# A change to a kernel

A Trainium2 kernel in raw Bass. Each change is traced through the code before it is run; then its result is given, and at the end why.

## The inputs

From the reference program:

~~~python
D_MODEL = 1024
BATCH = 1
SEQ = 512
DEPTH = 1
DEC_BATCH = 8
DEC_SEQ = 4
PAST_LEN = 4096
PAGE_SIZE = 128
D_RNN = D_MODEL
N_LRU_BLOCKS = 16
LRU_BLOCK = D_RNN // N_LRU_BLOCKS
LRU_CONV_W = 4
LRU_C = 8.0
D_CONV = D_MODEL
CONF_CONV_W = 31
N_EXPERTS = 16
N_GROUPS = 4
EXPERTS_PER_GROUP = N_EXPERTS // N_GROUPS
TOP_K = 2
D_EXPERT = D_MODEL // 2
N_IN = 2 * D_RNN + 2 * D_CONV + 2 * D_MODEL
SPLITS = [D_RNN, 2 * D_RNN, 2 * D_RNN + D_CONV, 2 * D_RNN + 2 * D_CONV, 2 * D_RNN + 2 * D_CONV + D_MODEL]
RMS_EPS = 1e-6
LN_EPS = 1e-5
kernel_name = 'hawk_conformer_moe_adaln_step'
~~~

The reference program's inputs, by name, type and shape:

~~~text
x_prompt: float32 [1, 512, 1024]
x_sample: float32 [8, 4, 1024]
state_lru_h: float32 [1, 8, 1024]
state_lru_conv: float32 [1, 8, 3, 1024]
state_conf_conv: float32 [1, 8, 30, 1024]
c_prompt: float32 [1, 1024]
c_sample: float32 [8, 1024]
w_ada: float32 [1, 1024, 6144]
b_ada: float32 [1, 6144]
g_mix: float32 [1, 1024]
g_ffn: float32 [1, 1024]
w_in: float32 [1, 1024, 6144]
b_in: float32 [1, 6144]
lru_conv_w: float32 [1, 4, 1024]
lru_conv_b: float32 [1, 1024]
lru_wa: float32 [1, 16, 64, 64]
lru_ba: float32 [1, 1024]
lru_wx: float32 [1, 16, 64, 64]
lru_bx: float32 [1, 1024]
lru_lambda: float32 [1, 1024]
w_lru_o: float32 [1, 1024, 1024]
conf_conv_w: float32 [1, 31, 1024]
conf_conv_b: float32 [1, 1024]
conf_ln_g: float32 [1, 1024]
conf_ln_b: float32 [1, 1024]
w_conf_o: float32 [1, 1024, 1024]
w_out: float32 [1, 1024, 1024]
w_router: float32 [1024, 16]
b_router: float32 [16]
w_gate: float32 [1, 16, 1024, 512]
w_up: float32 [1, 16, 1024, 512]
w_down: float32 [1, 16, 512, 1024]
g_final: float32 [1024]
~~~

## The kernel

This version passes the check below. Parts that the changes do not touch are left out, as marked.

~~~python
from contextlib import ExitStack
import concourse.bass as bass
from concourse import mybir
F32 = mybir.dt.float32
BF16 = mybir.dt.bfloat16
I32 = mybir.dt.int32
ALU = mybir.AluOpType
ACT = mybir.ActivationFunctionType
AX = mybir.AxisListType.X
P = 128
D = 1024
KC = D // P
TP = 512
NS, TS = 8, 4
TSAMP = NS * TS
T = TP + TSAMP
HALF = T // 2
NSEQ = 1 + NS
TILES = [P, P, P, P, TSAMP]
NT = len(TILES)
GC = 4
GW = GC * P
W3, W30 = 3, 30
NE, NG, EG = 16, 4, 4
DE = D // 2
CAP = P
MORE = (T - 1) // P
AHEAD = 3
MAX_OVER = 2 * T * 4 // (4 * P + 1)
RMS_EPS, LN_EPS = 1e-6, 1e-5
assert MORE == 4
R_LCONV, R_H0, R_CW, R_LW = 0, 24, 32, 63
R_CB, R_LNG, R_LNB, R_BA, R_BX, R_LAM, R_GMIX, R_LB, R_BIN = 67, 68, 69, 70, 71, 72, 73, 74, 75
NVEC = 81
G_U, G_GATE, G_CA, G_CB, G_BL, G_BC = 0, 2, 4, 6, 8, 10
def weight_stream():
    s = [("ada", g) for g in range(4)]
    s += [("in", g) for g in (G_CA, G_CB, G_CA + 1, G_CB + 1, G_U, G_U + 1)]
    s += [("ada", g) for g in range(4, 12)]
    s += [("in", G_GATE), ("in", G_GATE + 1)]
    s += [("in", G_BC), ("co", 0), ("in", G_BC + 1), ("co", 1)]
    s += [("in", G_BL), ("lo", 0), ("in", G_BL + 1), ("lo", 1)]
    s += [("wo", 0), ("wo", 1)]
    return s
def build(nc, a):
    stream = weight_stream()
    NSTREAM = len(stream)
    RING = 3
    assert NSTREAM % RING == 0
    with ExitStack() as ctx:
        def sb(name, shape, dt=F32):
            return ctx.enter_context(nc.sbuf_tensor(name, shape, dt))
        def sem(name):
            return ctx.enter_context(nc.semaphore(name))
# ... lines 55 to 57 left out
        region_d = sb("region_d", [P, 8704])
        region_e = sb("region_e", [P, 2176])
        def carve(region, at, dims):
            n = 1
            for d in dims:
                n *= d
            v = region[:, at:at + n]
            if len(dims) == 2:
                return v.rearrange("p (a b) -> p a b", a=dims[0])
            if len(dims) == 3:
                return v.rearrange("p (a b c) -> p a b c", a=dims[0], b=dims[1])
            return v
        wslot = [carve(ring_a, s * KC * GW, (KC, GW)) for s in range(RING)]
        xt = carve(region_c, 0, (NT, D))
        mod1 = carve(region_c, 5120, (4 * GW,))
        mod2 = carve(region_c, KC * T, (8 * GW,))
        dc = carve(region_c, 0, (KC, T))
# ... lines 75 to 78 left out
        glu = carve(region_b, 4352, (KC, W30 + T))
# ... lines 80 to 102 left out
        act_g = carve(region_d, 3 * D, (DE,))
        act_t = carve(region_d, 3 * D + DE, (DE // P, P))
        yb = carve(region_d, 4 * D, (2, D))
        gt2_bc = carve(region_d, 6 * D, (2, D))
        last_h = carve(region_d, 0, (D,))
        prod = carve(region_e, 0, (TS, NS, 31))
        bg = carve(region_e, 0, (GC, T))
        u_s = region_e[:, 1728:2176].rearrange("p (k s t) -> p k s t", k=KC, s=NS)
        gffn_bc = carve(region_e, 0, (D,))
        gfin_bc = carve(region_e, D, (D,))
        ya = carve(ring_a, 0, (2, D))
        yc = carve(ring_a, 2 * D, (2, D))
        yo = carve(ring_a, 4 * D, (2, D))
# ... lines 116 to 118 left out
        wu = [carve(r, 4096, (KC, DE)) for r in regs]
        wd = [carve(r, 8192, (DE // P, D)) for r in regs]
        ident = sb("ident", [P, P])
        ones = sb("ones", [P, P])
        tri = sb("tri", [P, P])
        rt = sb("rt", [P, KC, NVEC])
        sct = sb("sct", [P, KC, NSEQ])
        gate_w = [sb("wa_bd", [P, KC, P]), sb("wx_bd", [P, KC, P])]
        hlast = sb("hlast", [P, KC, 1 + TSAMP])
        modt = sb("modt", [P, 2 * KC, NSEQ])
        amod = sb("amod", [P, KC, NSEQ])
        sp4 = sb("sp4", [P, KC])
        spt = sb("spt", [P, 4, KC])
# ... lines 132 to 147 left out
        ps = ctx.enter_context(nc.psum_tensor("ps", [P, 8, 512], F32))
        mod_scr = nc.dram_tensor("mod_scr", (NSEQ, 6 * D), F32, kind="Internal").ap()
        hf_scr = nc.dram_tensor("hf_scr", (T, D), F32, kind="Internal").ap()
        y_scr = nc.dram_tensor("y_scr", ((NE + MAX_OVER) * CAP, D), F32, kind="Internal").ap()
# ... lines 152 to 171 left out
        ovt_f = sb("ovt_f", [P, 3, MAX_OVER])
        ovt = sb("ovt", [P, 1 + MAX_OVER], I32)
        ov4 = sb("ov4", [P, NE])
        ovkey = sb("ovkey", [P, NT])
        w_full = [sem(f"w_full{s}") for s in range(RING)]
        ada_ps = sem("ada_ps")
        crow_in = sem("crow_in")
        vec_in = sem("vec_in")
        sconf_in = sem("sconf_in")
        bd_in = sem("bd_in")
        bd_zero = sem("bd_zero")
        x_in = sem("x_in")
        bias_in = sem("bias_in")
        bias2_in = sem("bias2_in")
        ada_act = sem("ada_act")
# ... lines 187 to 193 left out
        consts = sem("consts")
# ... lines 195 to 199 left out
        sct_ok = sem("sct_ok")
# ... lines 201 to 204 left out
        ada_ok = sem("ada_ok")
# ... lines 206 to 229 left out
        t_copied = sem("t_copied")
# ... lines 231 to 292 left out
        def cols(w, g):
            return w[0].rearrange("(k p) n -> p k n", p=P)[:, :, g * GW:(g + 1) * GW]
# ... lines 295 to 300 left out
        x_p, x_s = a["x_prompt"][0], a["x_sample"].rearrange("s t d -> (s t) d")
        def x_rows(t):
            return x_s if t == NT - 1 else x_p[t * P:(t + 1) * P, :]
        work = []
        for g in (G_CA, G_CB, G_CA + 1, G_CB + 1, G_U, G_U + 1, G_GATE, G_GATE + 1):
            work += [("in", g, m) for m in range(GC)]
            if g == G_GATE:
                work += [("mean", 0, 0)]
                work += [(x, 0, m) for m in range(GC) for x in ("r", "i")]
            if g == G_GATE + 1:
                work += [("var", 0, 0)]
        for h, w in ((0, "co"), (1, "co"), (0, "lo"), (1, "lo")):
            g = (G_BC if w == "co" else G_BL) + h
            work += [("in", g, m) for m in range(GC)] + [(w, h, m) for m in range(GC)]
            if (h, w) == (0, "co"):
                work += [(x, 1, m) for m in range(GC) for x in ("r", "i")]
        by_act = [w[0] not in ("co", "lo") for w in work]
        place = {w: n for n, w in enumerate(work)}
        def used(eng, n):
            kind, g = stream[n]
            if kind == "ada":
                eng.wait_ge(ada_ps, g + 1)
            elif kind == "wo":
                eng.wait_ge(out_ps, NT * (g + 1))
            else:
                eng.wait_ge(pairs, place[(kind, g, GC - 1)] + 1)
        def pair(n):
            return ps[:, 2 * (n % 2):2 * (n % 2) + 2, 0:HALF]
        def drained(eng, n):
            if n < 0:
                return
            if by_act[n]:
                eng.wait_ge(pair_act, sum(by_act[:n + 1]))
            else:
                eng.wait_ge(pair_dve, n + 1 - sum(by_act[:n + 1]))
        def two(v):
            return v.rearrange("p (h t) -> p h t", h=2)
        def seqs(v):
            return v.rearrange("p (s t) -> p s t", s=NS)
        class Chain:
            def __init__(self, eng, s):
                self.eng, self.s, self.n = eng, s, 0
            def do(self, ins):
                ins.then_inc(self.s, 1)
                self.n += 1
                return ins
            def wait(self):
                self.eng.wait_ge(self.s, self.n)
            def link(self, ins):
                self.do(ins)
                self.wait()
        LAST_DMAS = (1 + NS) + (1 + NS)
        block = ctx.enter_context(nc.Block())
        @block.sync
        def _(sp):
            sp.dma_start(crow[0:1, :], a["c_prompt"]).then_inc(crow_in, 16)
            sp.dma_start(crow[1:NSEQ, :], a["c_sample"]).then_inc(crow_in, 16)
            def load(n):
                if n >= RING:
                    used(sp, n - RING)
                kind, g = stream[n]
                sp.dma_start(wslot[n % RING], source[kind](g)).then_inc(w_full[n % RING], 16)
            load(0)
            sp.dma_start(mod1[0:NSEQ, :], a["b_ada"][:, 0:4 * GW].to_broadcast([NSEQ, 4 * GW]))\
              .then_inc(bias_in, 16)
            rows = [(R_LCONV, a["state_lru_conv"][0].rearrange("s j d -> (s j) d")),
                    (R_H0, a["state_lru_h"][0]), (R_CW, a["conf_conv_w"][0]), (R_LW, a["lru_conv_w"][0]),
# ... lines 368 to 398 left out
            sp.wait_ge(modt_tr, 1)
            sp.dma_start(mod2[0:1, :], a["b_ada"][:, 4 * GW:]).then_inc(bias2_in, 16)
            for n in range(10, 20):
                load(n)
            sp.wait_ge(ada_act, 8)
            sp.dma_start(mod_scr[:, 2 * D:], mod2[0:NSEQ, :]).then_inc(mod_store, 16)
            for n in range(20, 28):
                load(n)
            sp.wait_ge(mod_store, 16)
            def spread(dst, j):
                src = mod_scr[:, j * D:(j + 1) * D]
                sp.dma_start(dst[:, 0, :], src[0:1, :].to_broadcast([P, D])).then_inc(bc_in, 16)
                sp.dma_start(dst[0:TSAMP, 1, :], src[1:NSEQ, :].unsqueeze(1).to_broadcast([NS, TS, D]))\
                  .then_inc(bc_in, 16)
# ... lines 413 to 427 left out
            def load_expert(e, s, used):
                for w, src, full, q in ((wg, a["w_gate"], wg_full, gate_ps), (wu, a["w_up"], wu_full, up_ps),
                                        (wd, a["w_down"], wd_full, y_ps)):
                    if used is not None:
                        sp.wait_ge(q, used)
                    sp.dma_start(w[s], src[0, bass.ds(e, 1)].rearrange("e (k p) n -> p (e k) n", p=P))\
                      .then_inc(full[s], 16)
# ... lines 435 to 456 left out
            for t in range(NT):
                sp.wait_ge(fin_ok, t + 1)
                dst = a["yp"][0, t * P:(t + 1) * P, :] if t < NT - 1 else a["ys"].rearrange("s t d -> (s t) d")
                sp.dma_start(dst, yo[0:TILES[t], t % 2, :]).then_inc(y_out[t % 2], 16)
            sp.wait_ge(y_out[0], 16 * 3)
            sp.wait_ge(y_out[1], 16 * 2)
# ... lines 463 to 466 left out
        def _(pool):
# ... lines 468 to 470 left out
            ch.do(g.memset(tri[:, :], 0.0))
            ch.wait()
            g.affine_select(out=ident[:, :], in_=ident[:, :], compare_op=ALU.not_equal, fill=1.0,
                            base=0, pattern=[[-1, P]], channel_multiplier=1).then_inc(consts, 1)
            g.affine_select(out=tri[:, :], in_=tri[:, :], compare_op=ALU.is_ge, fill=1.0,
                            base=0, pattern=[[-1, P]], channel_multiplier=1).then_inc(consts, 1)
            g.memset(ones[:, :], 1.0).then_inc(consts, 1)
            for w in gate_w:
                g.memset(w[:, :, :], 0.0).then_inc(bd_zero, 1)
            g.memset(zero_row, 0.0).then_inc(zero_ok, 1)
            def table(dst, pattern, n, cm=0, base=0):
                r = dst.shape[0]
                ch.link(g.iota(iota_tmp[0:r, 0:n], pattern=pattern, base=base, channel_multiplier=cm))
                ch.link(g.tensor_copy(dst, iota_tmp[0:r, 0:n]))
# ... lines 485 to 496 left out
            ch.link(g.memset(valid[0:TSAMP, NT - 1:NT], 1.0))
            g.memset(eps_ln[:, :], LN_EPS).then_inc(consts, 1)
            pool.wait_ge(rt_ok, 1)
            for k in range(KC):
                g.tensor_copy(u_s[:, k, :, 0:W3], rt[:, k, R_LCONV:R_LCONV + NS * W3]
                              .rearrange("p (s j) -> p s j", j=W3)).then_inc(us_ok, 1)
            g.memset(u[:, :, 0:W3], 0.0).then_inc(us_ok, 1)
            g.memset(glu[:, :, 0:W30], 0.0).then_inc(conv_new, 1)
            def gate_glu(k):
                n = place[("in", G_CB + k // GC, k % GC)]
                pool.wait_ge(pair_act, sum(by_act[:n + 1]))
                g.tensor_tensor(glu[:, k, W30:], glu[:, k, W30:], sg[:, k % 2, :], ALU.mult).then_inc(conv_ok, 1)
            gate_glu(0)
            gate_glu(1)
# ... lines 511 to 547 left out
            def gather(e, s):
                g.indirect_dma_start(out=xg[:, s, :], out_offset=None, in_=hf_scr,
                                     in_offset=bass.IndirectOffsetOnAxis(ap=idx_i[:, e:e + 1], axis=0))\
                 .then_inc(xg_full[s], 16)
            def store(e, s):
                g.dma_start(y_scr[e * CAP:(e + 1) * CAP, :], yb[0:CAP, s, :]).then_inc(y_store[s], 16)
# ... lines 554 to 593 left out
        def _(act):
            s_ = nc.scalar
            ch = Chain(act, act_step)
            act.wait_ge(crow_in, 32)
            s_.activation(crow[0:NSEQ, :], crow[0:NSEQ, :], ACT.Silu).then_inc(csilu, 1)
            act.wait_ge(x_in, 16 * NT)
            junk1 = region_d[:, 4 * D:5 * D]
            act.wait_ge(ssq_clear, 1)
            for t in range(NT):
                n = TILES[t]
                s_.activation(junk1[0:n, :], xt[0:n, t, :], ACT.Square, accum_out=ssq[0:n, t:t + 1]).then_inc(ssq_ok, 1)
                act.wait_ge(ssq_ok, t + 1)
            act.wait_ge(sct_ok, 1)
            act.wait_ge(sp_ask, 1)
            s_.activation(spt[:, 1, :], spt[:, 0, :], ACT.Exp, scale=-1.0).then_inc(sp_exp, 1)
# ... lines 609 to 611 left out
            for t in range(NT):
                n = TILES[t]
                s_.activation(xt[0:n, t, :], xt[0:n, t, :], ACT.Copy, scale=rstd[0:n, t:t + 1]).then_inc(xn_ok, 1)
            act.wait_ge(modt_ok, 1)
            for t in range(NT - 1):
# ... lines 617 to 622 left out
            def drain(n):
                kind, g, m = work[n]
                act.wait_ge(pairs, n + 1)
                if kind == "in":
# ... lines 627 to 638 left out
                    else:
                        if m == 0 and g == G_BL + 1:
                            act.wait_ge(merged_ok, GC)
                        elif m == 0 and g != G_BC:
                            act.wait_ge(pair_dve, GC if g == G_BC + 1 else 2 * GC)
                        elif m == GC - 1 and g == G_BC:
                            act.wait_ge(xc_ok, KC)
# ... lines 646 to 658 left out
            def squares():
                act.wait_ge(cent_ok, 1)
                for k in range(KC):
                    if k >= 2:
                        act.wait_ge(sq_used, k - 1)
                    s_.activation(ln_sq[:, k % 2, :], dc[:, k, :], ACT.Square).then_inc(sq_ok, 1)
            act.wait_ge(consts, 4)
            for n in range(len(work)):
                if not by_act[n]:
                    continue
                kind, g, m = work[n]
                if (kind, g, m) == ("in", G_GATE, 0):
                    for j in range(4, 12):
                        act.wait_ge(ada_ps, j + 1)
                        s_.activation(mod2[0:NSEQ, (j - 4) * GW:(j - 3) * GW], ps[0:NSEQ, 6 + j % 2, :], ACT.Copy)\
                          .then_inc(ada_act, 1)
                    act.wait_ge(mod_store, 16)
                if (kind, g, m) == ("var", 0, 0):
                    squares()
                if (kind, g, m) == ("in", G_BC, 0):
                    act.wait_ge(ln_ok, 1)
                    for k in range(KC):
                        s_.activation(dc[:, k, :], dc[:, k, :], ACT.Silu, bias=rt[:, k, R_LNB:R_LNB + 1],
                                      scale=rt[:, k, R_LNG:R_LNG + 1]).then_inc(sn_ok, 1)
                drain(n)
                if kind == "i" and m == GC - 1:
                    act.wait_ge(sp_ok, 1)
                    act.wait_ge(pair_act, sum(by_act[:n + 1]))
                    for c in range(GC):
                        ins = s_.activation(tt[:, c, :], tt[:, c, :], ACT.Tanh,
                                            scale=sp4[:, g * GC + c:g * GC + c + 1])
                    ins.then_inc(t_ok, 1)
                if (kind, g, m) in (("in", G_GATE + 1, 1), ("in", G_BC + 1, 1)):
                    act.wait_ge(t_copied, 1 if g == G_GATE + 1 else 2)
                    s_.activation(tt[:, :, :], tt[:, :, :], ACT.Sqrt).then_inc(sqrt_ok, 1)
            def hft_half(t):
                n = TILES[t]
                act.wait_ge(hft_tr, t + 1)
                if t >= 2:
                    act.wait_ge(lg_ps, t - 1)
                s_.activation(hft[:, t % 2, 4:KC, 0:n],
                              ps[:, 5, :].rearrange("p (k c) -> p k c", k=4)[:, :, 0:n], ACT.Copy).then_inc(hft_act, 1)
            for t in range(NT):
                n = TILES[t]
# ... lines 703 to 713 left out
            def xgt_half(e):
                act.wait_ge(xgt_ps, e + 1)
                s_.activation(xgt[:, 4:KC, :], ps[:, 3, :].rearrange("p (k c) -> p k c", k=4), ACT.Copy)\
                  .then_inc(xgt_act, 1)
            def silu(e):
                act.wait_ge(gate_ps, e + 1)
                s_.activation(act_g, ps[:, 0, :], ACT.Silu).then_inc(silu_ok, 1)
            def y_half(e, s, stored=None):
                act.wait_ge(y_ps, e + 1)
                if stored is not None:
                    act.wait_ge(y_store[s], stored)
                s_.activation(yb[:, s, DE:], ps[:, 6, :], ACT.Copy).then_inc(y_act, 1)
            def turn(e):
                act.wait_ge(ht_ps, e + 1)
                s_.activation(act_t, ps[:, 4, :].rearrange("p (k c) -> p k c", k=DE // P), ACT.Copy)\
                  .then_inc(ht_ok, 1)
# ... lines 730 to 769 left out
        def _(pe):
            mm, tr = nc.tensor.matmul, nc.tensor.transpose
            pe.wait_ge(consts, 3)
            pe.wait_ge(csilu, 1)
            for k in range(KC):
# ... lines 775 to 778 left out
                ins = tr(ps[:, 5 + k // 4, (k % 4) * NVEC:(k % 4 + 1) * NVEC], vec[0:NVEC, k * P:(k + 1) * P],
                         ident[0:NVEC, 0:NVEC])
            ins.then_inc(vec_tr, 1)
            pe.wait_ge(sct_ok, 1)
            def ada(n, j):
                pe.wait_ge(w_full[n % RING], 16 * (n // RING + 1))
                bank = j % 2 if j < 4 else 6 + j % 2
                if j in (2, 3):
                    pe.wait_ge(ada_ok, j - 1)
                if j >= 6:
                    pe.wait_ge(ada_act, j - 5)
                if j >= 4:
                    mm(ps[0:NSEQ, bank, :], ones[0:1, 0:NSEQ], mod2[0:1, (j - 4) * GW:(j - 3) * GW], start=True, stop=False)
                for k in range(KC):
                    ins = mm(ps[0:NSEQ, bank, :], sct[:, k, :], wslot[n % RING][:, k, :],
                             start=(k == 0 and j < 4), stop=(k == KC - 1))
                ins.then_inc(ada_ps, 1)
            for j in range(4):
                ada(j, j)
            pe.wait_ge(sconf_in, 32)
            for b in range(4):
                if b == 0:
                    pe.wait_ge(rt_ok, 1)
                for j in range(4):
                    k, h = 2 * b + j // 2, j % 2
                    ins = tr(ps[:, 4 + b, j * 120:(j + 1) * 120], sconf[0:120, h, k * P:(k + 1) * P],
                             ident[0:120, 0:120])
                ins.then_inc(sconf_tr, 1)
            pe.wait_ge(ada_ok, 4)
            for j in range(2 * KC):
                ins = tr(ps[:, 2, j * NSEQ:(j + 1) * NSEQ], mod1[0:NSEQ, j * P:(j + 1) * P], ident[0:NSEQ, 0:NSEQ])
# ... lines 810 to 825 left out
            def chunk(n, w, m, rhs):
                for k in range(KC):
                    for h in range(2):
                        ins = mm(ps[:, 2 * (n % 2) + h, 0:HALF], w[:, k, m * P:(m + 1) * P],
                                 rhs[:, k, h * HALF:(h + 1) * HALF], start=(k == 0), stop=(k == KC - 1))
                return ins
            def rows_out(src, cols0, n, done):
                for k in range(KC):
                    ins = tr(ps[0:n, 4 + k // 4, (k % 4) * P:(k % 4 + 1) * P], src[:, k, cols0:cols0 + n], ident[:, :])
                ins.then_inc(last_tr, 1)
            rhs_of = {"in": hm, "co": dc, "lo": z}
            for n, (kind, g, m) in enumerate(work):
                if kind in rhs_of:
                    f = first_of[(kind, g)]
                    if m == 0:
                        pe.wait_ge(w_full[f % RING], 16 * (f // RING + 1))
                        if kind == "co":
                            pe.wait_ge(sn_ok, KC)
# ... lines 844 to 876 left out
                if (kind, g, m) == ("in", G_U, GC - 1):
                    pe.wait_ge(bd_in, 16 * 6)
                if (kind, g, m) == ("in", G_U + 1, GC - 1):
                    pe.wait_ge(bias2_in, 16)
                    for j in range(4, 12):
                        ada(first_of[("ada", j)], j)
                if (kind, g, m) == ("lo", 0, 0):
                    pe.wait_ge(last_sb, 2)
                    rows_out(hlast, 0, 33, 2)
            drained(pe, len(work) - 1)
            drained(pe, len(work) - 2)
            pe.wait_ge(merged_ok, KC)
            def w_out(t):
                n = TILES[t]
                for h in range(2):
                    f = first_of[("wo", h)]
                    pe.wait_ge(w_full[f % RING], 16 * (f // RING + 1))
                    j = 2 * t + h
                    if j >= 4:
                        pe.wait_ge(x1_half, j - 3)
                    for k in range(KC):
                        ins = mm(ps[0:n, j % 4, :], merged[:, k, t * P:t * P + n], wslot[f % RING][:, k, :],
                                 start=(k == 0), stop=(k == KC - 1))
                    ins.then_inc(out_ps, 1)
            def hf_turn(t):
                n = TILES[t]
                pe.wait_ge(hf_sum, t + 1)
                if t:
                    pe.wait_ge(hft_act, t)
                    pe.wait_ge(hft_dve, t)
                for k in range(KC):
                    ins = tr(ps[:, 4 + k // 4, (k % 4) * P:(k % 4) * P + n], hf[0:n, t % 2, k * P:(k + 1) * P],
                             ident[0:n, 0:n])
                ins.then_inc(hft_tr, 1)
            def logits(t):
                n = TILES[t]
                pe.wait_ge(hft_act, t + 1)
                pe.wait_ge(hft_dve, t + 1)
                for k in range(KC):
                    ins = mm(ps[0:n, 6, t * NE:(t + 1) * NE], hft[:, t % 2, k, 0:n], wr[:, k, :],
                             start=(k == 0), stop=(k == KC - 1))
                ins.then_inc(lg_ps, 1)
# ... lines 919 to 935 left out
            ins.then_inc(rank_ps, 1)
            def index(e, s, first=False):
                pe.wait_ge(mb_ok, e + 1)
                if not first:
                    pe.wait_ge(idx_cp, e)
                for t in range(NT):
                    ins = mm(ps[:, 7, 256 + 2 * s:258 + 2 * s], mb[:, s, t, :], tokid[:, t, :], start=(t == 0), stop=(t == NT - 1))
                ins.then_inc(idx_ps, 1)
            for e in range(AHEAD):
                index(e, e % 2, first=(e == 0))
            def xg_turn(e, s, n16):
                pe.wait_ge(xg_full[s], n16)
                for k in range(KC):
                    ins = tr(ps[:, 2 + k // 4, (k % 4) * P:(k % 4 + 1) * P], xg[:, s, k * P:(k + 1) * P], ident[:, :])
                ins.then_inc(xgt_ps, 1)
            def gate_up(e, s, n16):
                pe.wait_ge(xgt_act, e + 1)
                pe.wait_ge(xgt_dve, e + 1)
                for w, full, b, out_s in ((wg, wg_full, 0, gate_ps), (wu, wu_full, 1, up_ps)):
                    pe.wait_ge(full[s], n16)
                    for k in range(KC):
                        ins = mm(ps[:, b, :], xgt[:, k, :], w[s][:, k, :], start=(k == 0), stop=(k == KC - 1))
                    ins.then_inc(out_s, 1)
            def h_turn(e):
                pe.wait_ge(h_ok, e + 1)
                for k in range(DE // P):
                    ins = tr(ps[:, 4, k * P:(k + 1) * P], act_g[:, k * P:(k + 1) * P], ident[:, :])
                ins.then_inc(ht_ps, 1)
            def down(e, s, n16, before=True):
                pe.wait_ge(ht_ok, e + 1)
                pe.wait_ge(wd_full[s], n16)
                if before:
                    pe.wait_ge(y_act, e)
                    pe.wait_ge(y_dve, e)
                for k in range(DE // P):
                    for h in range(2):
                        ins = mm(ps[:, 5 + h, :], act_t[:, k, :], wd[s][:, k, h * DE:(h + 1) * DE],
                                 start=(k == 0), stop=(k == DE // P - 1))
                ins.then_inc(y_ps, 1)
            def step(e, s, pair_n, index_too=True, down_before=True, turn_next=True):
                gate_up(e, s, 16 * pair_n)
                if index_too:
                    index(e + AHEAD, 1 - s)
                if down_before:
                    down(e - 1, 1 - s, 16 * (pair_n - 1 + s))
                if turn_next:
                    xg_turn(e + 1, 1 - s, 16 * (pair_n + s))
                h_turn(e)
# ... lines 984 to 1030 left out
                pe.nop()
        @block.vector
        def _(dve):
            v = nc.vector
            ch = Chain(dve, dve_step)
            v.memset(ssq[:, :], 1.0).then_inc(ssq_clear, 1)
            dve.wait_ge(c_tr, 1)
            v.tensor_copy(sct[:, :, :], ps[:, 4, 0:KC * NSEQ].rearrange("p (k s) -> p k s", k=KC)).then_inc(sct_ok, 1)
            dve.wait_ge(vec_tr, 1)
            ch.link(v.tensor_copy(rt[:, 0:4, :], ps[:, 5, 0:4 * NVEC].rearrange("p (k r) -> p k r", k=4)))
            ch.do(v.tensor_copy(rt[:, 4:8, :], ps[:, 6, 0:4 * NVEC].rearrange("p (k r) -> p k r", k=4)))
            ch.wait()
            lam = rt[:, :, R_LAM]
            ch.link(v.tensor_scalar(spt[:, 0, :], lam, -1.0, None, ALU.mult))
            v.tensor_tensor(spt[:, 0, :], spt[:, 0, :], lam, ALU.max).then_inc(sp_ask, 1)
            v.tensor_copy(spt[:, 3, :], lam).then_inc(rt_ok, 1)
            dve.wait_ge(ssq_ok, NT)
            v.tensor_scalar(ssq[:, :], ssq[:, :], 1.0 / D, RMS_EPS, ALU.mult, ALU.add).then_inc(rms_ask, 1)
            dve.wait_ge(rms_sqrt, 1)
            def newton(n, lo, hi):
                r, q, w = rstd[0:n, lo:hi], nt1[0:n, lo:hi], ssq[0:n, lo:hi]
                ch.link(v.reciprocal(r, q))
                ch.link(v.tensor_tensor(q, r, r, ALU.mult))
                ch.link(v.tensor_tensor(q, q, w, ALU.mult))
                ch.link(v.tensor_scalar(q, q, -0.5, 1.5, ALU.mult, ALU.add))
                return v.tensor_tensor(r, r, q, ALU.mult)
# ... lines 1057 to 1065 left out
                ch.link(v.tensor_tensor(acc, acc, y2, ALU.mult))
                ch.link(v.tensor_scalar(acc, acc, 1.0 / c, None, ALU.add))
            ch.link(v.tensor_tensor(acc, acc, y_, ALU.mult))
            ch.link(v.tensor_scalar(e_, spt[:, 3, :], -1.0, 0.0, ALU.mult, ALU.max))
            ch.link(v.scalar_tensor_tensor(acc, acc, 2.0, e_, ALU.mult, ALU.add))
            v.tensor_scalar(acc, acc, 4.0, None, ALU.mult).then_inc(sp_ok, 1)
            def ada_rows(j, dst):
                dve.wait_ge(ada_ps, j + 1)
                dve.wait_ge(bias_in, 16)
                v.tensor_tensor(dst, ps[0:NSEQ, j % 2, :], dst, ALU.add).then_inc(ada_ok, 1)
            for j in range(4):
                ada_rows(j, mod1[0:NSEQ, j * GW:(j + 1) * GW])
            for b in range(4):
                dve.wait_ge(sconf_tr, b + 1)
                for k in range(2):
                    ins = v.tensor_copy(glu_s[:, 2 * b + k, :, 0:W30],
                                        ps[:, 4 + b, k * 240:(k + 1) * 240].rearrange("p (s j) -> p s j", s=NS))
                ins.then_inc(sconf_ok, 1)
# ... lines 1084 to 1096 left out
            for k in range(KC):
                dst = seqs(hm[:, k, TP:])
                src = seqs(ps[:, 4 + k // 4, (k % 4) * P:(k % 4) * P + TSAMP])
                ch.do(v.tensor_tensor(dst, src, amod[:, k, 1:].unsqueeze(2).to_broadcast([P, NS, TS]), ALU.mult))
            ch.wait()
            for k in range(KC):
                dst = seqs(hm[:, k, TP:])
                ins = v.tensor_tensor(dst, dst, modt[:, k, 1:].unsqueeze(2).to_broadcast([P, NS, TS]), ALU.add)
            ins.then_inc(hm_dve, 1)
            def conformer(k):
                dve.wait_ge(conv_ok, k + 1)
                acc = dc[:, k, 0:TP]
                ch.link(v.tensor_scalar(acc, glu[:, k, 0:TP], rt[:, k, R_CW:R_CW + 1], rt[:, k, R_CB:R_CB + 1],
                                        ALU.mult, ALU.add))
                for j in range(1, 31):
                    ch.link(v.scalar_tensor_tensor(acc, glu[:, k, j:j + TP], rt[:, k, R_CW + j:R_CW + j + 1], acc,
                                                   ALU.mult, ALU.add))
                dve.wait_ge(prod_ok, k + 1)
                out = dc[:, k, TP:].rearrange("p (s t) -> p t s", s=NS)
                v.tensor_reduce(out, prod, AX, ALU.add).then_inc(prod_used, 1)
                dve.wait_ge(prod_used, k + 1)
                v.tensor_scalar(dc[:, k, TP:], dc[:, k, TP:], rt[:, k, R_CB:R_CB + 1], None, ALU.add).then_inc(dc_ok, 1)
            def lru_conv(k):
                m = k % GC
# ... lines 1121 to 1136 left out
            def lru(g):
# ... lines 1138 to 1141 left out
                ch.link(v.tensor_scalar(rec, tt, 1.0, None, ALU.add))
                v.reciprocal(rec, rec).then_inc(t_copied, 1)
                dve.wait_ge(t_copied, g + 1)
                ch.link(v.tensor_copy(hst[:, 0, 0:GC], ii[:, :, 0]))
                dve.wait_ge(sqrt_ok, g + 1)
# ... lines 1147 to 1152 left out
                def step(x, s):
                    return x[:, :, TP:].rearrange("p m (s t) -> p m s t", s=NS)[:, :, :, s]
# ... lines 1155 to 1164 left out
            def last_rows(i, n, bank_rows):
                dve.wait_ge(last_tr, i + 1)
                dst = (last_glu, last_u, last_h)[i]
                if i == 2:
                    dve.wait_ge(z_ok, 2)
                for h in range(2):
                    ins = v.tensor_copy(dst[0:n, h * 512:(h + 1) * 512], ps[0:n, 4 + h, :])
                ins.then_inc(last_sb, 1)
# ... lines 1173 to 1178 left out
            dve.wait_ge(pair_act, sum(by_act[:n + 1]))
            v.tensor_tensor(dc, dc, ln_mean.unsqueeze(1).to_broadcast([P, KC, T]), ALU.subtract).then_inc(cent_ok, 1)
            last_rows(0, 62, 0)
            lru(0)
            n = place[("var", 0, 0)]
            dve.wait_ge(pair_act, sum(by_act[:n + 1]))
            ch.link(v.reciprocal(ln_rstd, ln_rstd))
            v.tensor_tensor(dc, dc, ln_rstd.unsqueeze(1).to_broadcast([P, KC, T]), ALU.mult).then_inc(ln_ok, 1)
            for k in range(GC, KC):
                if k == GC:
# ... lines 1189 to 1243 left out
            def hf_turn(t):
                n = TILES[t]
                dve.wait_ge(hft_tr, t + 1)
                if t >= 2:
                    dve.wait_ge(lg_ps, t - 1)
                v.tensor_copy(hft[:, t % 2, 0:4, 0:n],
                              ps[:, 4, :].rearrange("p (k c) -> p k c", k=4)[:, :, 0:n]).then_inc(hft_dve, 1)
# ... lines 1251 to 1264 left out
            for t in range(NT):
                n = TILES[t]
                dve.wait_ge(lg_ps, NT)
                ch.do(v.tensor_tensor(lg[0:n, t, :], ps[0:n, 6, t * NE:(t + 1) * NE], br[0:n, :], ALU.add))
            ch.wait()
            def c16(x):
                return x.unsqueeze(2).to_broadcast([P, NT, NE])
            def row16(x):
                return x[:, :].unsqueeze(1).to_broadcast([P, NT, NE])
# ... lines 1274 to 1318 left out
            def row_masks(e, s):
                for t in range(NT):
                    ins = v.tensor_scalar(mb[:, s, t, :], slot_row[:, :], key[:, t, bass.ds(e, 1)], None, ALU.is_equal)
                ins.then_inc(mb_ok, 1)
            def row_index(e, s):
                dve.wait_ge(idx_ps, e + 1)
                v.tensor_copy(idx_f[:, s, :], ps[:, 7, 256 + 2 * s:258 + 2 * s]).then_inc(idx_cp, 1)
                dve.wait_ge(idx_cp, e + 1)
                v.scalar_tensor_tensor(idx_i[:, bass.ds(e, 1)], idx_f[:, s, 1:2], float(P), idx_f[:, s, 0:1],
                                       ALU.mult, ALU.add).then_inc(idx_ok, 1)
# ... lines 1329 to 1332 left out
            def xgt_half(e):
                dve.wait_ge(xgt_ps, e + 1)
                v.tensor_copy(xgt[:, 0:4, :], ps[:, 2, :].rearrange("p (k c) -> p k c", k=4)).then_inc(xgt_dve, 1)
            def hidden(e):
                dve.wait_ge(up_ps, e + 1)
                dve.wait_ge(silu_ok, e + 1)
                v.tensor_tensor(act_g, act_g, ps[:, 1, :], ALU.mult).then_inc(h_ok, 1)
            def y_half(e, s, stored=None):
                dve.wait_ge(y_ps, e + 1)
                if stored is not None:
                    dve.wait_ge(y_store[s], stored)
                v.tensor_copy(yb[:, s, 0:DE], ps[:, 5, :]).then_inc(y_dve, 1)
            def step(e, s, index_too=True, masks_too=True, y_before=True, stored=None, turn_next=True):
                hidden(e)
                if index_too:
                    row_index(e + AHEAD, 1 - s)
                if y_before:
                    y_half(e - 1, 1 - s, stored)
                if turn_next:
                    xgt_half(e + 1)
                if masks_too:
                    row_masks(e + AHEAD + 1, s)
# ... lines 1355 to 1358 left out
            for j in range(MORE):
                ch.do(v.tensor_scalar(ovf[:, :, j], cnt[:, :], float(CAP * (j + 1)), None, ALU.is_gt))
            ch.wait()
            flags = ovf[:, :, :].rearrange("p e j -> p (e j)")
            ch.link(v.memset(ovr[:, 0, :], 1.0))
# ... lines 1364 to 1382 left out
            for j in range(MORE):
                ch.do(v.tensor_scalar(start[:, :, j], start[:, :, j], -float(CAP * (j + 1)), None, ALU.add))
            ch.wait()
            ch.do(v.tensor_tensor(step_[:, :, 0], start[:, :, 0], base_e[:, :], ALU.subtract))
            for j in range(1, MORE):
# ... lines 1388 to 1409 left out
            with dve.If(n_over > 0):
                with dve.Fori(0, n_over) as k:
                    e = dve.value_load(ovt[0:1, bass.ds(k, 1)], min_val=0, max_val=NE - 1)
                    v.tensor_scalar(ovkey[:, :], key[:, :, bass.ds(e, 1)].rearrange("p t o -> p (t o)"),
                                    ovt_f[:, 1, bass.ds(k, 1)], None, ALU.subtract).then_inc(ov_key, 1)
                    dve.wait_ge(ov_key, k + 1)
                    for t in range(NT):
# ... lines 1417 to 1434 left out
            def finish(t):
                n = TILES[t]
                dve.wait_ge(fin_act, t + 1)
                v.tensor_scalar(ssq[0:n, t:t + 1], ssq[0:n, t:t + 1], 1.0 / D, RMS_EPS, ALU.mult, ALU.add)\
                 .then_inc(rms_ask, 1)
                dve.wait_ge(rms_sqrt, NT + t + 2)
                ch.link(newton(n, t, t + 1))
                if t >= 2:
                    dve.wait_ge(y_out[t % 2], 16 * (t // 2))
                v.scalar_tensor_tensor(yo[0:n, t % 2, :], x1[0:n, t, :], rstd[0:n, t:t + 1], gfin_bc[0:n, :],
                                       ALU.mult, ALU.mult).then_inc(fin_ok, 1)
# ... lines 1446 to 1456 left out
_INS = ['x_prompt', 'x_sample', 'state_lru_h', 'state_lru_conv', 'state_conf_conv', 'c_prompt', 'c_sample',
# ... lines 1458 to 1460 left out
_OUTS = [('yp', (1, 512, 1024)), ('ys', (8, 4, 1024)), ('hp', (1, 1, 1024)), ('lcp', (1, 1, 3, 1024)),
         ('ccp', (1, 1, 30, 1024)), ('hs', (1, 8, 1024)), ('lcs', (1, 8, 3, 1024)), ('ccs', (1, 8, 30, 1024))]
def kernel(**inputs):
# ... lines 1464 to 1468 left out
    for name in _INS:
        x = _np.ascontiguousarray(inputs[name])
        arrays[f"in_{name}"] = x
        aps[name] = nc.dram_tensor(f"in_{name}", x.shape, mybir.dt.from_np(x.dtype), kind="ExternalInput").ap()
    for name, shape in _OUTS:
        aps[name] = nc.dram_tensor(f"out_{name}", shape, F32, kind="ExternalOutput").ap()
# ... lines 1475 to 1478 left out
~~~

## The check

Each version is built for the chip and then run in the instruction-level simulator with its race detector on. The run must end, and the outputs must be finite and agree with the reference within bounds. A version can fail by a data race, a semaphore race, a deadlock, NaN or inf, wrong values, a read of memory that it has not written, or a refusal by the build. The simulator fills memory that was never written with NaN and refuses most reads of bytes that still belong to an earlier tile.

## Change 1, to the kernel above

~~~diff
--- before.py
+++ after.py
@@ -20,6 +20,7 @@
 NT = len(TILES)
 GC = 4
 GW = GC * P
+CT = 32
 W3, W30 = 3, 30
 NE, NG, EG = 16, 4, 4
 DE = D // 2
@@ -106,6 +107,7 @@
         gt2_bc = carve(region_d, 6 * D, (2, D))
         last_h = carve(region_d, 0, (D,))
         prod = carve(region_e, 0, (TS, NS, 31))
+        odd = region_e[:, 1024:1024 + TP]
         bg = carve(region_e, 0, (GC, T))
         u_s = region_e[:, 1728:2176].rearrange("p (k s t) -> p k s t", k=KC, s=NS)
         gffn_bc = carve(region_e, 0, (D,))
@@ -122,7 +124,9 @@
         ones = sb("ones", [P, P])
         tri = sb("tri", [P, P])
         rt = sb("rt", [P, KC, NVEC])
-        sct = sb("sct", [P, KC, NSEQ])
+        sct = sb("sct", [P, KC, CT])
+        sel = sb("sel", [P, CT])
+        ada_tmp = region_d[:, 5 * D:6 * D].rearrange("p (s n) -> p s n", s=2)
         gate_w = [sb("wa_bd", [P, KC, P]), sb("wx_bd", [P, KC, P])]
         hlast = sb("hlast", [P, KC, 1 + TSAMP])
         modt = sb("modt", [P, 2 * KC, NSEQ])
@@ -175,6 +179,10 @@
         ovkey = sb("ovkey", [P, NT])
         w_full = [sem(f"w_full{s}") for s in range(RING)]
         ada_ps = sem("ada_ps")
+        ada_cp = sem("ada_cp")
+        ada_sum = sem("ada_sum")
+        sct_zero = sem("sct_zero")
+        sel_mat = sem("sel_mat")
         crow_in = sem("crow_in")
         vec_in = sem("vec_in")
         sconf_in = sem("sconf_in")
@@ -304,10 +312,9 @@
         work = []
         for g in (G_CA, G_CB, G_CA + 1, G_CB + 1, G_U, G_U + 1, G_GATE, G_GATE + 1):
             work += [("in", g, m) for m in range(GC)]
-            if g == G_GATE:
+            if g == G_GATE + 1:
                 work += [("mean", 0, 0)]
                 work += [(x, 0, m) for m in range(GC) for x in ("r", "i")]
-            if g == G_GATE + 1:
                 work += [("var", 0, 0)]
         for h, w in ((0, "co"), (1, "co"), (0, "lo"), (1, "lo")):
             g = (G_BC if w == "co" else G_BL) + h
@@ -346,6 +353,8 @@
                 return ins
             def wait(self):
                 self.eng.wait_ge(self.s, self.n)
+            def wait_but_one(self):
+                self.eng.wait_ge(self.s, self.n - 1)
             def link(self, ins):
                 self.do(ins)
                 self.wait()
@@ -475,6 +484,7 @@
             g.affine_select(out=tri[:, :], in_=tri[:, :], compare_op=ALU.is_ge, fill=1.0,
                             base=0, pattern=[[-1, P]], channel_multiplier=1).then_inc(consts, 1)
             g.memset(ones[:, :], 1.0).then_inc(consts, 1)
+            g.memset(sct[:, :, :], 0.0).then_inc(sct_zero, 1)
             for w in gate_w:
                 g.memset(w[:, :, :], 0.0).then_inc(bd_zero, 1)
             g.memset(zero_row, 0.0).then_inc(zero_ok, 1)
@@ -668,10 +678,15 @@
                     continue
                 kind, g, m = work[n]
                 if (kind, g, m) == ("in", G_GATE, 0):
-                    for j in range(4, 12):
-                        act.wait_ge(ada_ps, j + 1)
-                        s_.activation(mod2[0:NSEQ, (j - 4) * GW:(j - 3) * GW], ps[0:NSEQ, 6 + j % 2, :], ACT.Copy)\
-                          .then_inc(ada_act, 1)
+                    for j in range(4, 13):
+                        if j < 12:
+                            act.wait_ge(ada_ps, j + 1)
+                            act.wait_ge(ada_sum, j - 1)
+                            s_.activation(ada_tmp[:, j % 2, :], ps[:, 6 + j % 2, :], ACT.Copy).then_inc(ada_cp, 1)
+                        if j > 4:
+                            act.wait_ge(ada_sum, j)
+                            s_.activation(mod2[0:NSEQ, (j - 5) * GW:(j - 4) * GW], ps[0:NSEQ, 4 + (j - 1) % 2, :],
+                                          ACT.Copy).then_inc(ada_act, 1)
                     act.wait_ge(mod_store, 16)
                 if (kind, g, m) == ("var", 0, 0):
                     squares()
@@ -688,8 +703,8 @@
                         ins = s_.activation(tt[:, c, :], tt[:, c, :], ACT.Tanh,
                                             scale=sp4[:, g * GC + c:g * GC + c + 1])
                     ins.then_inc(t_ok, 1)
-                if (kind, g, m) in (("in", G_GATE + 1, 1), ("in", G_BC + 1, 1)):
-                    act.wait_ge(t_copied, 1 if g == G_GATE + 1 else 2)
+                if (kind, g, m) in (("var", 0, 0), ("in", G_BC + 1, 1)):
+                    act.wait_ge(t_copied, 1 if kind == "var" else 2)
                     s_.activation(tt[:, :, :], tt[:, :, :], ACT.Sqrt).then_inc(sqrt_ok, 1)
             def hft_half(t):
                 n = TILES[t]
@@ -782,19 +797,29 @@
             pe.wait_ge(sct_ok, 1)
             def ada(n, j):
                 pe.wait_ge(w_full[n % RING], 16 * (n // RING + 1))
-                bank = j % 2 if j < 4 else 6 + j % 2
+                if j >= 2:
+                    pe.wait_ge(ada_cp, j - 1)
+                for k in range(KC):
+                    q = k % 4
+                    ins = mm(ps[q * CT:(q + 1) * CT, j % 2 if j < 4 else 6 + j % 2, :], sct[:, k, :],
+                             wslot[n % RING][:, k, :], start=(k < 4), stop=(k >= KC - 4))
+                ins.then_inc(ada_ps, 1)
+            def ada_add(j):
+                pe.wait_ge(ada_cp, j + 1)
                 if j in (2, 3):
                     pe.wait_ge(ada_ok, j - 1)
                 if j >= 6:
                     pe.wait_ge(ada_act, j - 5)
+                out = ps[0:CT, 2 + j % 2 if j < 4 else 4 + j % 2, :]
                 if j >= 4:
-                    mm(ps[0:NSEQ, bank, :], ones[0:1, 0:NSEQ], mod2[0:1, (j - 4) * GW:(j - 3) * GW], start=True, stop=False)
-                for k in range(KC):
-                    ins = mm(ps[0:NSEQ, bank, :], sct[:, k, :], wslot[n % RING][:, k, :],
-                             start=(k == 0 and j < 4), stop=(k == KC - 1))
-                ins.then_inc(ada_ps, 1)
+                    mm(out, ones[0:1, 0:CT], mod2[0:1, (j - 4) * GW:(j - 3) * GW], start=True, stop=False)
+                mm(out, sel[:, :], ada_tmp[:, j % 2, :], start=(j < 4), stop=True).then_inc(ada_sum, 1)
+            pe.wait_ge(sel_mat, P // CT)
             for j in range(4):
                 ada(j, j)
+                if j:
+                    ada_add(j - 1)
+            ada_add(3)
             pe.wait_ge(sconf_in, 32)
             for b in range(4):
                 if b == 0:
@@ -880,6 +905,9 @@
                     pe.wait_ge(bias2_in, 16)
                     for j in range(4, 12):
                         ada(first_of[("ada", j)], j)
+                        if j > 4:
+                            ada_add(j - 1)
+                    ada_add(11)
                 if (kind, g, m) == ("lo", 0, 0):
                     pe.wait_ge(last_sb, 2)
                     rows_out(hlast, 0, 33, 2)
@@ -1034,8 +1062,13 @@
             v = nc.vector
             ch = Chain(dve, dve_step)
             v.memset(ssq[:, :], 1.0).then_inc(ssq_clear, 1)
+            dve.wait_ge(consts, 3)
+            for q in range(P // CT):
+                v.tensor_copy(sel[q * CT:(q + 1) * CT, :], ident[q * CT:(q + 1) * CT, q * CT:(q + 1) * CT])\
+                 .then_inc(sel_mat, 1)
             dve.wait_ge(c_tr, 1)
-            v.tensor_copy(sct[:, :, :], ps[:, 4, 0:KC * NSEQ].rearrange("p (k s) -> p k s", k=KC)).then_inc(sct_ok, 1)
+            dve.wait_ge(sct_zero, 1)
+            v.tensor_copy(sct[:, :, 0:NSEQ], ps[:, 4, 0:KC * NSEQ].rearrange("p (k s) -> p k s", k=KC)).then_inc(sct_ok, 1)
             dve.wait_ge(vec_tr, 1)
             ch.link(v.tensor_copy(rt[:, 0:4, :], ps[:, 5, 0:4 * NVEC].rearrange("p (k r) -> p k r", k=4)))
             ch.do(v.tensor_copy(rt[:, 4:8, :], ps[:, 6, 0:4 * NVEC].rearrange("p (k r) -> p k r", k=4)))
@@ -1044,6 +1077,17 @@
             ch.link(v.tensor_scalar(spt[:, 0, :], lam, -1.0, None, ALU.mult))
             v.tensor_tensor(spt[:, 0, :], spt[:, 0, :], lam, ALU.max).then_inc(sp_ask, 1)
             v.tensor_copy(spt[:, 3, :], lam).then_inc(rt_ok, 1)
+            def ada_copy(j):
+                dve.wait_ge(ada_ps, j + 1)
+                v.tensor_copy(ada_tmp[:, j % 2, :], ps[:, j % 2, :]).then_inc(ada_cp, 1)
+            def ada_rows(j):
+                dst = mod1[0:NSEQ, j * GW:(j + 1) * GW]
+                dve.wait_ge(ada_sum, j + 1)
+                dve.wait_ge(bias_in, 16)
+                v.tensor_tensor(dst, ps[0:NSEQ, 2 + j % 2, :], dst, ALU.add).then_inc(ada_ok, 1)
+            ada_copy(0)
+            ada_copy(1)
+            ada_rows(0)
             dve.wait_ge(ssq_ok, NT)
             v.tensor_scalar(ssq[:, :], ssq[:, :], 1.0 / D, RMS_EPS, ALU.mult, ALU.add).then_inc(rms_ask, 1)
             dve.wait_ge(rms_sqrt, 1)
@@ -1069,12 +1113,11 @@
             ch.link(v.tensor_scalar(e_, spt[:, 3, :], -1.0, 0.0, ALU.mult, ALU.max))
             ch.link(v.scalar_tensor_tensor(acc, acc, 2.0, e_, ALU.mult, ALU.add))
             v.tensor_scalar(acc, acc, 4.0, None, ALU.mult).then_inc(sp_ok, 1)
-            def ada_rows(j, dst):
-                dve.wait_ge(ada_ps, j + 1)
-                dve.wait_ge(bias_in, 16)
-                v.tensor_tensor(dst, ps[0:NSEQ, j % 2, :], dst, ALU.add).then_inc(ada_ok, 1)
-            for j in range(4):
-                ada_rows(j, mod1[0:NSEQ, j * GW:(j + 1) * GW])
+            ada_copy(2)
+            ada_rows(1)
+            ada_copy(3)
+            ada_rows(2)
+            ada_rows(3)
             for b in range(4):
                 dve.wait_ge(sconf_tr, b + 1)
                 for k in range(2):
@@ -1105,12 +1148,16 @@
             ins.then_inc(hm_dve, 1)
             def conformer(k):
                 dve.wait_ge(conv_ok, k + 1)
-                acc = dc[:, k, 0:TP]
-                ch.link(v.tensor_scalar(acc, glu[:, k, 0:TP], rt[:, k, R_CW:R_CW + 1], rt[:, k, R_CB:R_CB + 1],
-                                        ALU.mult, ALU.add))
-                for j in range(1, 31):
-                    ch.link(v.scalar_tensor_tensor(acc, glu[:, k, j:j + TP], rt[:, k, R_CW + j:R_CW + j + 1], acc,
-                                                   ALU.mult, ALU.add))
+                acc = (dc[:, k, 0:TP], odd)
+                ch.do(v.tensor_scalar(acc[0], glu[:, k, 0:TP], rt[:, k, R_CW:R_CW + 1], rt[:, k, R_CB:R_CB + 1],
+                                      ALU.mult, ALU.add))
+                ch.do(v.tensor_scalar(acc[1], glu[:, k, 1:1 + TP], rt[:, k, R_CW + 1:R_CW + 2], None, ALU.mult))
+                for j in range(2, 31):
+                    ch.wait_but_one()
+                    ch.do(v.scalar_tensor_tensor(acc[j % 2], glu[:, k, j:j + TP], rt[:, k, R_CW + j:R_CW + j + 1],
+                                                 acc[j % 2], ALU.mult, ALU.add))
+                ch.wait()
+                ch.do(v.tensor_tensor(acc[0], acc[0], acc[1], ALU.add))
                 dve.wait_ge(prod_ok, k + 1)
                 out = dc[:, k, TP:].rearrange("p (s t) -> p t s", s=NS)
                 v.tensor_reduce(out, prod, AX, ALU.add).then_inc(prod_used, 1)
~~~

### Trace

**Step 1: the hunks.**
- `CT = 32`.
- `odd` is region_e columns 1024 to 1536.
- `sct` widens to [P, 8, 32]; `sel` [P, 32] is new; `ada_tmp` is region_d columns 5120 to 6144, two slots of 512.
- New semaphores: `ada_cp`, `ada_sum`, `sct_zero`, `sel_mat`.
- `work`: mean and the first r/i move behind G_GATE + 1, with var after them.
- `wait_but_one` waits for n - 1.
- Pool clears `sct`.
- ACT: a two-stage ada loop, j = 4..12, over banks 6/7 and 4/5.
- ACT: the first Sqrt moves from ("in", G_GATE + 1, 1) to ("var", 0, 0).
- PE: `ada` writes four quadrants; `ada_add` writes banks 2/3 or 4/5.
- DVE: builds `sel`, waits for `sct_zero`, and runs `ada_copy`/`ada_rows` in a new order.
- DVE: `conformer` uses two accumulators.

**Step 2: setup.** Pool's memset of `sct` increments `sct_zero`; DVE waits for it, then writes columns 0 to 8 and increments `sct_ok`. PE waits for `sct_ok`, so all 32 columns are written before use. `sel` is four copies of diagonal 32×32 blocks of `ident`, at starts 0, 32, 64, 96, behind `dve.wait_ge(consts, 3)`. `pe.wait_ge(sel_mat, P // CT)` needs 4, and the loop gives 4. The result is four stacked identities. The growth is 736 + 128 bytes per partition.

**Step 3: are the quadrant matmuls legal and arithmetically right?** For k = 0..7, q = k % 4 and the output is `ps[q * CT:(q + 1) * CT, ...]`. k = 0..3 start the quadrants; k = 4..7 add to the same four. The starts in one bank look as if they might clear one another. By the Trainium skill's PSUM page, a first matmul clears the bank only on the quadrants that it writes, and groups in different quadrants are independent. Its TensorE page lists starts 0/32/64/96 as column tiles, and different column tiles may share a bank. All 128 rows end finite, because the padded weights are zeros. `sel.T @ ada_tmp` adds the four partial sums, so rows 0 to 8 hold the full product.

**Step 4: first ada phase, by count.** PE runs ada 0, ada 1, add 0, ada 2, add 1, ada 3, add 2, add 3. DVE runs copy 0, copy 1, rows 0, then the norm work, then copy 2, rows 1, copy 3, rows 2, rows 3.
- ada 2 reuses bank 0 and waits `ada_cp` ≥ 1; ada 3 waits 2.
- copy 2 rewrites slot 0 after rows 0 has waited `ada_sum` ≥ 1, so add 0 has read it. copy 3 follows rows 1, which waited 2.
- add 2 reuses bank 2 and waits `ada_ok` ≥ 1; add 3 waits 2.
- `modt` transposes reuse bank 2 behind `pe.wait_ge(ada_ok, 4)`.

Could the earlier DVE position close a cycle? rows 0 now precedes `dve.wait_ge(ssq_ok, NT)`. It needs weights 0 and 1 and the bias; neither weight has a `used` wait because n < 3. `sp_ask` and `rt_ok` are already issued. SP's middle lines are left out; no printed dependency runs backward.

**Step 5: second phase.** PE runs ada 4, ada 5, add 4, ada 6, add 5, and so on to add 11. `ada_cp` stands at 4 and PE's add 3 has waited for that before ada 4, so ACT's increments cannot mix with DVE's.
- ACT j = 4: `ada_ps` ≥ 5, `ada_sum` ≥ 3; writes slot 0; `ada_cp` = 5.
- j = 5: `ada_sum` ≥ 4; writes slot 1, `ada_cp` = 6. Then `ada_sum` ≥ 5, met by add 4, which waits only for `ada_cp` ≥ 5. Bank 4 goes to mod2 slice 0.
- j = 8: `ada_sum` ≥ 7 means add 6 has read slot 0. ada 8 had waited `ada_cp` ≥ 7, so bank 6 was free. Then `ada_sum` ≥ 8 lets bank 5 of add 7 go to slice 3.
- j = 12: `ada_sum` ≥ 12 copies bank 5 to slice 7; `ada_act` = 8.

add 6 waits `ada_act` ≥ 1 before reusing bank 4; add 11 waits 6 before bank 5. The bias matmul for slice j - 4 runs before that slice is overwritten, since ACT waits for its sum. SP's store waits for `ada_act` 8, as it must. No cycle appears.

**Step 6: other users of banks 4 and 5.** `rows_out` also writes them and `last_rows(0)` reads them on DVE after the mean. The calls for `glu` and `u` are in left-out PE lines, so whether a row export straddles the ada phase cannot be settled here. The visible export of `hlast` at ("lo", 0, 0) is far later. PE's later pairs do pass behind ACT's drain of G_GATE, which follows all eight ada copies in ACT's FIFO. `sconf` and `hm` data in those banks are consumed before the input products that precede ada 4.

**Step 7: `ada_tmp` bytes.** `junk1` ends at 5120, where `ada_tmp` starts. `yb` (4096 to 6144) is used much later. `act_t` ends at 4096. Other carvings of region_d are left out and are not guessed.

**Step 8: moved work.** DVE waits mean, subtracts, exports rows, and enters `lru(0)`, which gives `t_copied` and then waits for `sqrt_ok`. ACT drains r/i, does Tanh, and at var runs `squares()`, needing `cent_ok`, which is given before `lru(0)`. PE's var product needs those squares, not `lru`. ACT drains var, then waits `t_copied` ≥ 1 and runs Sqrt. Thus DVE's `sqrt_ok` is reached without waiting for DVE's var step. `place` and `by_act` are recomputed from the new list. The removed Sqrt position also removed a `t_copied` wait ahead of `squares()`; ln_sq's place is not printed. An unseen PE wait at G_GATE + 1 on a result after mean would deadlock, but no printed line has one.

**Step 9: convolution.** The first operations give n0 + 1 (acc 0) and n0 + 2 (acc 1). At j = 2 the wait is n0 + 1, so acc 0 is complete; at j = 3 it is n0 + 2. At j = 30 the count before it is n0 + 30, and waiting n0 + 29 covers j = 28. `ch.wait()` then covers both before the final add. Even taps plus bias and odd taps give all 31.

`odd` at 1024 to 1536 clears `prod` (ends at 992) and `u_s` (starts at 1728). `bg` covers it later, with ACT behind `ln_ok`. The final add has no direct wait, but DVE is strict FIFO, and the following reduce is waited for through `prod_used` before `dc_ok` is issued. The next `conformer` therefore cannot overwrite `odd` under that read.

**Step 10: weighing.** No printed line gives a certain failure. The riskiest new access is the use of banks 4/5 by `ada_add`: its own reuse is closed by `pe.wait_ge(ada_act, j - 5)`, while its meeting with the first row exports rests on left-out lines. A race there, or an alias of `ada_tmp`, is the main residual risk. A deadlock from the moved mean is second. The forecast is a pass with moderate confidence.

Verdict before the run: it passes the check (chance of passing: 66 in 100).

### Result

The version passed the check.

## Why change 1 passed

A near version failed with a data race:

~~~text
RaceCondition: Serialization hazard (Pool instruction with Q7 core 2 writing SBUF partitions 32-47 then Pool instruction with Q7 core 0 writing SBUF partitions 32-47): the earlier instruction is Pool instruction #11 and engine Pool is only synchronized with Pool instructions through #10 when the current instruction issues; two Q7 cores both reading, or both writing, the same 16 SBUF partitions at the same time can corrupt data and hang the Pool engine (seen on trn2 hardware). Make the Pool engine wait for the earlier instruction's completion before it issues the current one.
Earlier instruction:
[cut]
~~~

From that version to this one:

~~~diff
--- before.py
+++ after.py
@@ -183,4 +183,5 @@
         ada_sum = sem("ada_sum")
         sct_zero = sem("sct_zero")
+        sel_mat = sem("sel_mat")
         crow_in = sem("crow_in")
         vec_in = sem("vec_in")
@@ -484,9 +485,5 @@
                             base=0, pattern=[[-1, P]], channel_multiplier=1).then_inc(consts, 1)
             g.memset(ones[:, :], 1.0).then_inc(consts, 1)
-            pool.wait_ge(consts, 3)
             g.memset(sct[:, :, :], 0.0).then_inc(sct_zero, 1)
-            for q in range(P // CT):
-                ins = g.tensor_copy(sel[q * CT:(q + 1) * CT, :], ident[q * CT:(q + 1) * CT, q * CT:(q + 1) * CT])
-                ins.then_inc(sct_zero, 1)
             for w in gate_w:
                 g.memset(w[:, :, :], 0.0).then_inc(bd_zero, 1)
@@ -818,5 +815,5 @@
                     mm(out, ones[0:1, 0:CT], mod2[0:1, (j - 4) * GW:(j - 3) * GW], start=True, stop=False)
                 mm(out, sel[:, :], ada_tmp[:, j % 2, :], start=(j < 4), stop=True).then_inc(ada_sum, 1)
-            pe.wait_ge(sct_zero, 1 + P // CT)
+            pe.wait_ge(sel_mat, P // CT)
             for j in range(4):
                 ada(j, j)
@@ -1066,4 +1063,8 @@
             ch = Chain(dve, dve_step)
             v.memset(ssq[:, :], 1.0).then_inc(ssq_clear, 1)
+            dve.wait_ge(consts, 3)
+            for q in range(P // CT):
+                v.tensor_copy(sel[q * CT:(q + 1) * CT, :], ident[q * CT:(q + 1) * CT, q * CT:(q + 1) * CT])\
+                 .then_inc(sel_mat, 1)
             dve.wait_ge(c_tr, 1)
             dve.wait_ge(sct_zero, 1)
~~~

The easiest place to break was `sel`, four copies whose operands start at partitions 0, 32, 64 and 96. Here `v.tensor_copy(sel[q * CT:(q + 1) * CT, :], ...)` builds it on DVE behind `dve.wait_ge(consts, 3)`, and `pe.wait_ge(sel_mat, P // CT)` holds PE for all four.

The near version built it with `g.tensor_copy` on Pool, directly after `g.memset(sct[:, :, :], 0.0)`. Pool had waited `consts` ≥ 3 before that memset, but not for the memset itself. Q7 cores are counted from the operand's start partition. A 128-partition memset from 0 puts core 2 on partitions 32-47; the q = 1 copy, starting at 32, puts core 0 there. The message reports exactly that pair of cores, both writing, with Pool synchronized only through #10. Instruction #11 is likely the `sct` memset, since the listing is cut. The tensors differ; shared partitions suffice. This rule comes from the message, beside the GPSIMD page's warning that consecutive Pool instructions are no barrier between cores.

In the passing version the added Pool work is only the `sct` memset, which starts at 0 over all 128 partitions like its neighbours `ones` and `gate_w`, so each core keeps its own partitions. A chip run of either version: not run.

The trace in hindsight. Step 2 decided the `sel` part: it placed the copies at 0, 32, 64, 96 on DVE behind `consts`, and tied `sct_zero` and `sct_ok` together. It did not weigh the added Pool memset against its Pool neighbours for Q7 cores, which is the near version's fault. The counts of steps 4, 5 and 9 recompute correctly, for example the wait of n0 + 29 at j = 30, and so do step 2's 736 + 128 bytes. The result settles for the simulator the doubts of step 6 (banks 4/5 against the row exports), step 7 (other carvings of region_d) and step 8 (an unseen PE wait and ln_sq's place). Those three rested partly on left-out lines.

To carry over. When a change adds Pool instructions whose operands start at different partitions, count the Q7 cores from each start and check for a wait on the earlier instruction wherever two different cores write the same 16 partitions, even in different tensors.
